# A change to a kernel

A Trainium2 kernel in Tile. Each change is traced through the code before it is run; then its result is given, and at the end why.

## The inputs

From the reference program:

~~~python
D_MODEL = 1024
BATCH = 1
SEQ = 256
DEPTH = 1
CHUNK = 64
SSM_INNER = 1024
SSM_HEAD_DIM = 64
SSM_HEADS = SSM_INNER // SSM_HEAD_DIM
SSM_GROUPS = 2
SSM_STATE = 128
SSM_CONV = 4
SSM_CONV_DIM = SSM_INNER + 2 * SSM_GROUPS * SSM_STATE
LRU_WIDTH = 1024
LRU_BLOCKS = 16
LRU_BLOCK = LRU_WIDTH // LRU_BLOCKS
LRU_CONV = 4
LRU_C = 8.0
FFN_DIM = 3072
FFN_CONV = 3
N_BRANCHES = 2
RMS_EPS = 1e-6
IN_SPLITS = (
    SSM_INNER,
    SSM_INNER + SSM_CONV_DIM,
    SSM_INNER + SSM_CONV_DIM + SSM_HEADS,
    SSM_INNER + SSM_CONV_DIM + SSM_HEADS + LRU_WIDTH,
    SSM_INNER + SSM_CONV_DIM + SSM_HEADS + 2 * LRU_WIDTH,
)
N_IN = SSM_INNER + SSM_CONV_DIM + SSM_HEADS + 2 * LRU_WIDTH + N_BRANCHES * D_MODEL
N_BRANCH = 4
BRANCH_W = D_MODEL // 2
DN_HEADS = 4
DN_DK = BRANCH_W // DN_HEADS
DN_DV = BRANCH_W // DN_HEADS
DN_CHUNK = 64
CONV_W = 4
GM_GROUPS = 4
GM_CH = BRANCH_W // GM_GROUPS
GM_CHUNK = 128
SW_HEADS = 8
SW_KV_HEADS = 2
SW_HD = BRANCH_W // SW_HEADS
def setup_inputs(seed=0):
    out = dict(first_inputs(seed))
    for name, value in second_inputs(seed + 1).items():
        if name != "x":
            out[name + "_2"] = value
    return out
def setup_inputs(seed=0):
    import zlib
    import numpy as np
    out = dict(_drawn_inputs(seed))
    spreads = {}
    factors = {'lru_br': 27.634,
     'lru_bi': 8.0,
     'gate_b': 7.344,
     'ffn_conv_b': 2.719,
     'norm_mem_2': 8.0,
     'gm_norm_2': 15.675,
     'sinks_2': 42.408,
     'a_log_2': 4.158,
     'dt_bias_2': 3.186,
     'dn_norm_2': 8.0,
     'spatial_b_2': 8.0}
    for name, (base, spread) in spreads.items():
        noise = np.random.default_rng([zlib.crc32(name.encode()), seed]).standard_normal(out[name].shape)
        drawn = base * np.exp(spread * noise) if base else spread * noise
        out[name] = __import__('jax').numpy.asarray(drawn.astype(out[name].dtype))
    for name, factor in factors.items():
        out[name] = (out[name] * factor).astype(out[name].dtype)
    return out
~~~

## The kernel

This version passes the check below. Parts that the changes do not touch are left out, as marked.

~~~python
from contextlib import ExitStack
import concourse.bass as bass
import concourse.tile as tile
from concourse import mybir
from concourse._compat import with_exitstack
from concourse.masks import make_identity
F32 = mybir.dt.float32
F32R = mybir.dt.float32r
AF = mybir.ActivationFunctionType
ALU = mybir.AluOpType
AX = mybir.AxisListType
P = 128
S = 256
D = 1024
NT = D // P
HW = 1024
EPS = 1e-6
NEG = -float(2.0**100)
NTP = 5
# ... lines 20 to 57 left out
class Weights:
# ... lines 59 to 61 left out
        self.raw_bufs, self.bufs = raw_bufs, bufs
# ... lines 63 to 84 left out
    def _split(self, n):
        nc = self.nc
        n = min(n, len(self.halves))
        while self.ns < n:
# ... lines 89 to 93 left out
            nc.scalar.copy(hi, raw)
            nc.vector.tensor_tensor(out=lo, in0=raw, in1=hi.bitcast(F32), op=ALU.subtract)
# ... lines 96 to 140 left out
                if n < self.per_tick and name in self.sides and self.ready(self.sides[name][1]):
                    self.step(name)
                    n += 1
@with_exitstack
def two_blocks_kernel(
    ctx: ExitStack,
# ... lines 147 to 152 stand in the diff
    lruw: bass.AP,
    wsT: bass.AP,
    lvl: bass.AP,
    post: bass.AP,
    gbias: bass.AP,
    w_in: bass.AP,
    w_pa: bass.AP,
    w_pb: bass.AP,
    w_o: bass.AP,
    w_mk: bass.AP,
    w_mv: bass.AP,
    w_fu: bass.AP,
    w_fd: bass.AP,
    w_in2: bass.AP,
    w_up2: bass.AP,
    w_o2: bass.AP,
    out: bass.AP,
):
    nc = tc.nc
    cp = ctx.enter_context(tc.tile_pool(name="cp", bufs=1))
    wp = ctx.enter_context(tc.tile_pool(name="wp", bufs=1))
    big = ctx.enter_context(tc.tile_pool(name="big", bufs=1))
    tp = ctx.enter_context(tc.tile_pool(name="tp", bufs=2))
    sm = ctx.enter_context(tc.tile_pool(name="sm", bufs=2))
    pp = ctx.enter_context(tc.tile_pool(name="pp", bufs=4, space=bass.MemoryType.PSUM))
    pm = ctx.enter_context(tc.tile_pool(name="pm", bufs=4, space=bass.MemoryType.PSUM))
    dp = ctx.enter_context(tc.tile_pool(name="dp", bufs=1, space=bass.MemoryType.DRAM))
    def bank(name):
        return pm.tile([P, 512], F32, tag="pm", name=name)
    def pbank(name):
        return pp.tile([P, 512], F32, tag="pp", name=name)
    def act8(tag, name, dt=F32, n=NT):
        return big.tile([P, n, S], dt, tag=tag, name=name)
    def tmp(name, n=512, tag="t", bufs=NTP):
        return tp.tile([P, n], F32, tag=tag, bufs=bufs, name=name)
    def v2(ap):
        return ap.rearrange("p (j t) -> p j t", j=2)
    def v4(ap):
        return ap.rearrange("p (h c) -> p h c", h=4)
    chunks = (
        [w_in[i] for i in range(26)]
        + [w_pa[i] for i in range(4)]
        + [w_pb[i] for i in range(4)]
# ... lines 196 to 206 left out
    X = big.tile([P, 2, D], F32, tag="X", name="X")
    nc.sync.dma_start(X[:, 0, :], x[0:P, :])
    nc.scalar.dma_start(X[:, 1, :], x[P : 2 * P, :])
    pc = cp.tile([P, NCOL], F32, name="pc")
    nc.sync.dma_start(pc, pcol)
    W.load(2)
    wsmall = cp.tile([P, 8, 24], F32, name="wsmall")
    nc.sync.dma_start(wsmall, wsm.rearrange("p (k c) -> p k c", k=8))
    W.load(3)
    pr = cp.tile([P, NROW], F32, name="pr")
    nc.sync.dma_start(pr, prow)
    def col(name, i):
        c = COL[name] + i
        return pc[:, c : c + 1]
    def row(name):
        r = ROW[name]
        return pr[:, r : r + dict(ROWS)[name]]
    ident = cp.tile([P, P], F32, name="ident")
    ident2r = cp.tile([P, 2 * P], F32R, name="ident2r")
# ... lines 226 to 232 stand in the diff
    eps1 = cp.tile([P, 1], F32, name="eps1")
    epsq = cp.tile([P, 1], F32, name="epsq")
    warm = cp.tile([P, 1], F32, name="warm")
    def constants():
        nc.vector.memset(eps1, EPS)
        nc.vector.memset(epsq, EPS * 128.0)
        nc.scalar.sqrt(warm, eps1)
        make_identity(nc, ident)
        nc.gpsimd.memset(one, 1.0)
        nc.gpsimd.affine_select(
            out=triu, in_=one, compare_op=ALU.is_ge, fill=0.0, base=0,
            pattern=[[1, P]], channel_multiplier=-1,
        )
        tril = tmp("tril", P)
        nc.gpsimd.affine_select(
            out=tril, in_=one, compare_op=ALU.is_ge, fill=0.0, base=0,
            pattern=[[-1, P]], channel_multiplier=1,
        )
        for i in range(2):
            nc.vector.tensor_copy(ident2r[:, i * P : (i + 1) * P], ident)
# ... lines 253 to 261 stand in the diff
        nc.vector.tensor_scalar(swmr[:, P : 2 * P], tril, NEG, None, op0=ALU.mult)
    def split(hi, lo, src):
        i = nc.scalar.copy(hi, src)
        nc.vector.tensor_tensor(out=lo, in0=src, in1=hi.bitcast(F32), op=ALU.subtract)
        return i
    def small_w(c0, n, nm):
        a = cp.tile([P, 16 * n + P], F32R, name=f"{nm}a")
# ... lines 269 to 272 left out
    def small_proj(o, hh, hl, a, n, nm):
        pf = bank(f"{nm}f")
# ... lines 275 to 280 left out
        f = sm.tile([P, S], F32, tag="spf", name=f"{nm}_f", bufs=1)
        nc.vector.tensor_copy(f, pf[:, 0:S])
        yield 5
        ps = bank(f"{nm}t")
        for tt in range(2):
            nc.tensor.transpose(ps[:, tt * P : (tt + 1) * P], f[:, tt * P : (tt + 1) * P],
                                ident)
# ... lines 288 to 290 left out
    def rows(o, src, nm, wait):
# ... lines 292 to 296 left out
        pT = bank(nm)
        for tt in range(2):
            nc.tensor.transpose(pT[:, tt * P : (tt + 1) * P], cat[:, tt].bitcast(F32), ident)
# ... lines 300 to 303 left out
    def softplus(o, v, n, nm):
# ... lines 305 to 308 left out
        nc.scalar.activation(e, ab, AF.Exp, scale=-1.0)
        den = sm.tile([P, n], F32, tag="spd", name=f"{nm}_den", bufs=1)
        nc.vector.tensor_scalar(den, e, 2.0, None, op0=ALU.add)
        nc.vector.reciprocal(den, den)
# ... lines 313 to 326 left out
    def proj_fm(name, xh, xl, kouter=False):
        wh, wl = W.next()
        if kouter:
            ps = [pbank(f"{name}_{j}")[:, 0:S] for j in range(2)]
            for k in range(8):
                for j in range(2):
                    f = slice(j * P, (j + 1) * P)
# ... lines 334 to 339 left out
        ps = [b[:, 0:S], b[:, S : 2 * S]]
        for j in range(2):
            f = slice(j * P, (j + 1) * P)
# ... lines 343 to 349 left out
        ps = [[(c0, pbank(f"{name}_{tt}{c0}")) for c0 in range(0, 512, w2[tt])]
              for tt in range(2)]
# ... lines 352 to 374 left out
    def norm_tm(h, src, nm, whole=False):
        ss = sm.tile([P, 2], F32, tag="nss", name=f"{nm}_ss", bufs=4)
        r = sm.tile([P, 1], F32, tag="nr", name=f"{nm}_r", bufs=4)
        if whole:
            nc.scalar.activation(h, src, AF.Square, accum_out=ss[:, 0:1])
            a = nc.scalar.activation(r, ss[:, 0:1], AF.Sqrt, bias=eps1, scale=1.0 / D)
            nc.vector.reciprocal(r, r)
        else:
            sq = tmp(f"{nm}_sq0")
            nc.scalar.activation(sq, src[:, 0:512], AF.Square, accum_out=ss[:, 0:1])
            sq = tmp(f"{nm}_sq1")
            nc.vector.scalar_tensor_tensor(
                sq, in0=src[:, 512:1024], scalar=1.0, in1=src[:, 512:1024], op0=ALU.mult,
                op1=ALU.mult, accum_out=ss[:, 1:2])
            a = rstd(r, ss, 1.0 / D)
        for g in range(2):
            q = slice(g * 512, (g + 1) * 512)
            b = nc.vector.tensor_scalar(h[:, q], src[:, q], r, None, op0=ALU.mult)
        return a, b
    def to_fm(h, hh, hl, wname, nm, wait, each=None):
        banks = [bank(f"{nm}_t{b}") for b in range(4)]
        for tt in range(2):
            for b in range(4):
                for j in range(2):
                    k = 2 * b + j
                    nc.tensor.transpose(banks[b][:, j * S + tt * P : j * S + (tt + 1) * P],
                                        h[:, tt, k * P : (k + 1) * P], ident)
            if tt == 0:
                yield wait
        with tc.high_priority():
            for b in range(4):
                two = [(2 * b + j, banks[b][:, j * S : (j + 1) * S]) for j in range(2)]
                for k, ps in two:
                    nc.scalar.activation(hh[:, k, :], ps, AF.Identity, scale=col(wname, k))
                for k, ps in two:
                    nc.vector.scalar_tensor_tensor(
                        hl[:, k, :], in0=ps, scalar=col(wname, k),
                        in1=hh[:, k, :].bitcast(F32), op0=ALU.mult, op1=ALU.subtract)
                if each:
                    each(b)
    def out_proj(nm, xk, nchunk, i, then, last, before=None):
# ... lines 416 to 418 left out
        O = big.tile([P, 2, D], F32, tag="b0", name=f"{nm}_O")
        ss = sm.tile([P, 2, 3], F32, tag="oss", name=f"{nm}_oss", bufs=1)
        with tc.issue_after(last.ins):
            nc.scalar.sqrt(warm, eps1)
        for g in range(2):
            def done(tt, c0, ps):
# ... lines 425 to 427 left out
                sq = tmp(f"{nm}_osq{g}{tt}{c0}", n)
                nc.scalar.activation(sq, ps, AF.Square, accum_out=ss[:, tt, i : i + 1])
                if i == 1 and n == S:
                    nc.vector.tensor_tensor(out=ss[:, tt, 1:2], in0=ss[:, tt, 0:1],
                                            in1=ss[:, tt, 1:2], op=ALU.add)
                if q.stop == D:
                    r = sm.tile([P, 1], F32, tag="nr", name=f"{nm}_or{tt}", bufs=4)
                    rstd(r, ss[:, tt, i - 1 : i + 1], 1.0 / D)
                nc.vector.tensor_tensor(out=O[:, tt, q], in0=ps, in1=wrow[:, q], op=ALU.mult)
                if q.stop == D:
                    then(tt, O, r)
            yield from proj_tm(f"{nm}{g}", xk, nchunk, done, g == 1, before)
    def add_residual(tt, O, r):
        for g in range(2):
            q = slice(g * 512, (g + 1) * 512)
# ... lines 443 to 445 left out
    def rowbc(o, hi, lo, i):
        nc.tensor.matmul(o, hi[:, i : i + 1].to_broadcast([P, P]), identr,
                         start=True, stop=False)
        nc.tensor.matmul(o, lo[:, i : i + 1].to_broadcast([P, P]), identr,
                         start=False, stop=True)
    def conv(outs, ps, wname, tiles, n, taps, bname=None):
        for o, p, i in zip(outs, ps, tiles):
            w = col(wname, (taps - 1) * n + i)
            if bname is None:
                nc.scalar.activation(o, p, AF.Identity, scale=w)
            else:
                nc.scalar.activation(o, p, AF.Identity, scale=w, bias=col(bname, i))
        for o, p, i in zip(outs, ps, tiles):
            for d in range(1, taps):
                nc.vector.scalar_tensor_tensor(
                    o[:, d:S], in0=p[:, 0 : S - d], scalar=col(wname, (taps - 1 - d) * n + i),
                    in1=o[:, d:S], op0=ALU.mult, op1=ALU.add)
    HH = act8("HH", "HH1", F32R)
    HL = act8("HL", "HL1", F32R)
    wv = Weave(1)
    lamc = COL["lru_lambda"]
    nlam = cp.tile([P, 8], F32, name="nlam")
    sp8 = cp.tile([P, 8], F32, name="sp8")
    nsp8 = cp.tile([P, 8], F32, name="nsp8")
    lw = big.tile([P, 2, 8, P], F32, tag="lw", name="lw")
# ... lines 471 to 478 left out
    def side_dt():
        yield 7
        yield from small_proj(dt, HH, HL, dtab[0], 16, "psd")
        nc.vector.tensor_tensor(
            out=dt, in0=dt, in1=row("ssm_dt_bias").unsqueeze(1).to_broadcast([P, 2, 16]),
# ... lines 484 to 487 left out
        nc.vector.scalar_tensor_tensor(
            adt, in0=dt, scalar=-1.0, in1=ea.unsqueeze(1).to_broadcast([P, 2, 16]),
            op0=ALU.mult, op1=ALU.mult)
        yield 13
        pcs = bank("pcs")
        nc.tensor.matmul(pcs[:, 0:32], triu, adt.rearrange("p t h -> p (t h)"),
                         start=True, stop=True)
        nc.tensor.matmul(pcs[:, 32:48], one, adt[:, 0, :], start=True, stop=True)
        nc.vector.tensor_copy(cs, pcs[:, 0:48])
        yield from rows(csT, cs[:, 0:32].rearrange("p (t h) -> p t h", t=2), "pcT", 5)
        nc.vector.tensor_scalar(ncs, cs[:, 0:32], -1.0, None, op0=ALU.mult)
        nc.vector.tensor_tensor(out=ncb, in0=cs[:, 32:48], in1=cs[:, 0:16], op=ALU.subtract)
# ... lines 500 to 503 left out
    bBC = big.tile([P, 2048], F32, tag="b9", name="bBC")
    BC = bBC[:, 0:1024].rearrange("p (k t) -> p k t", k=4)
    CB = bBC[:, 1024 : 1024 + 768].rearrange("p (g l) -> p g l", g=2)
    XS = act8("b0", "XS")
    XD = big.tile([P, 2, D], F32, tag="b1", name="XD")
    def side_ssd():
        yield ("bc", 9)
        for g in range(2):
            pb = bank(f"pcb{g}")
            Bg = BC[:, g, :]
            Cg = BC[:, 2 + g, :]
            nc.tensor.matmul(pb[:, 128:384], Bg[:, 0:128], Cg, start=True, stop=True)
            nc.tensor.matmul(pb[:, 0:128], Bg[:, 128:256], Cg[:, 128:256],
                             start=True, stop=True)
            nc.vector.tensor_copy(CB[:, g, :], pb[:, 0:384])
# ... lines 519 to 534 stand in the diff
            py = bank(f"py{t}")
            Mh = [Ms.pop(2 * t + j) for j in range(2)]
            for tt in range(2):
                for j in range(2):
                    c = slice(64 * (2 * t + j), 64 * (2 * t + j) + 64)
                    nc.tensor.matmul(
                        py[64 * j : 64 * j + 64, P * tt : S], XD[:, tt, c],
                        Mh[j][:, 128:384] if tt == 0 else Mh[j][:, 0:128],
                        start=tt == 0, stop=tt == 1)
# ... lines 544 to 550 stand in the diff
                pt = bank(f"pxt{p}")
                for tt in range(2):
                    for i in range(2):
                        nc.tensor.transpose(
                            pt[:, tt * S + i * P : tt * S + (i + 1) * P],
                            XS[:, 2 * p + i, tt * P : (tt + 1) * P], ident)
                for tt in range(2):
                    nc.vector.tensor_tensor(
                        out=XD[:, tt, p * S : (p + 1) * S].rearrange("p (h d) -> p h d", d=64),
                        in0=pt[:, tt * S : (tt + 1) * S].rearrange("p (h d) -> p h d", d=64),
                        in1=dt[:, tt, 4 * p : 4 * p + 4].unsqueeze(2).to_broadcast([P, 4, 64]),
                        op=ALU.mult)
                if p == 3:
                    yield ("z", 1)
# ... lines 565 to 572 stand in the diff
    RB = act8("b6", "RB")
    IB = act8("b7", "IB")
    GY = act8("b8", "GY")
    LA = act8("b5", "LA")
    yb = {}
    def side_lru():
        yield ("ssd", 0)
        W.first = True
        for i in range(8):
            yield (f"lx{i // 2}", 5)
            pg = bank(f"pg{i}")
# ... lines 584 to 586 left out
            nc.scalar.activation(RB[:, i, :], pg[:, 0:S], AF.Sigmoid, bias=col("lru_br", i))
            nc.scalar.activation(IB[:, i, :], pg[:, S : 2 * S], AF.Sigmoid,
                                 bias=col("lru_bi", i))
            yield 1
        for hf in range(2):
            q = slice(4 * hf, 4 * hf + 4)
# ... lines 593 to 595 left out
            nc.scalar.activation(LA[:, q, :], RB[:, q, :], AF.Exp, scale=-1.0)
# ... lines 597 to 604 left out
        for hf in range(2):
            q = slice(4 * hf, 4 * hf + 4)
# ... lines 607 to 613 left out
        with tc.issue_after(root.ins):
            for hf in range(2):
                q = slice(4 * hf, 4 * hf + 4)
                nc.scalar.activation(GY[:, q, :], GY[:, q, :], AF.Gelu_apprx_tanh)
        for hf in range(2):
            q = slice(4 * hf, 4 * hf + 4)
            nc.vector.tensor_tensor(out=GY[:, q, :], in0=GY[:, q, :], in1=RB[:, q, :],
                                    op=ALU.mult)
        YBH = act8("b6", "YBH", F32R)
        YBL = act8("b7", "YBL", F32R)
        for hf in range(2):
            q = slice(4 * hf, 4 * hf + 4)
# ... lines 626 to 628 left out
    def side_gn():
# ... lines 630 to 632 left out
        sq = tmp("gnsq")
        for g in range(2):
            for i in range(4 * g, 4 * g + 4, 2):
                q = slice(i, i + 2)
# ... lines 637 to 642 left out
            nc.vector.tensor_tensor(out=sq[:, g * S : (g + 1) * S], in0=SZ[:, 4 * g, :],
                                    in1=SZ[:, 4 * g + 1, :], op=ALU.add)
        yield 8
        pg = bank("pgn")
        for i in range(4):
            nc.tensor.matmul(pg[:, i : i + 1], sq[:, i * P : (i + 1) * P], one[:, 0:1],
                             start=True, stop=True)
        r = sm.tile([P, 4], F32, name="gnr", bufs=1)
        nc.scalar.activation(r, pg[:, 0:4], AF.Sqrt, bias=eps1, scale=1.0 / 512)
        nc.vector.reciprocal(r, r)
# ... lines 653 to 656 left out
        r = bank("pgr")
        for i in range(4):
            rowbc(r[:, i * P : (i + 1) * P], rh, rl, i)
        YAH = act8("b4", "YAH", F32R)
        YAL = act8("b2", "YAL", F32R)
        for i in range(8):
            g = i // 4
            nc.vector.scalar_tensor_tensor(
                XS[:, i, :], in0=XS[:, i, :], scalar=col("ssm_norm", i),
                in1=r[:, g * S : (g + 1) * S], op0=ALU.mult, op1=ALU.mult)
            if i % 2 == 1:
                q = slice(i - 1, i + 1)
                split(YAH[:, q, :], YAL[:, q, :], XS[:, q, :])
        ya["h"], ya["l"] = YAH, YAL
    em = {}
    def side_mem():
        yield ("pa", 0)
# ... lines 674 to 686 stand in the diff
        yield from to_fm(O[0], hh, hl, wname, nm, (f"{nm}1", 6))
    class Merged:
        def __init__(self, src, hi, lo, nm):
            self.src, self.hi, self.lo, self.nm = src, hi, lo, nm
        def ready(self, tt, c):
            wv.add(f"{self.nm}_{c}{tt}", self.turn(tt, c))
        def turn(self, tt, c):
            yield 3
            b = bank(f"{self.nm}b{tt}{c}")
            for k in range(4):
                f = (4 * c + k) * P
                nc.tensor.transpose(b[:, k * P : (k + 1) * P], self.src[:, tt, f : f + P], ident)
            o = (slice(None), slice(4 * c, 4 * c + 4), slice(tt * P, (tt + 1) * P))
            with tc.high_priority():
                self.last = nc.scalar.copy(self.hi[o], v4(b))
                nc.vector.tensor_tensor(out=self.lo[o], in0=v4(b), in1=self.hi[o].bitcast(F32),
                                        op=ALU.subtract)
# ... lines 704 to 706 left out
        def out(self, nm, i, then):
            yield from out_proj(
                nm, lambda k: (self.hi[:, k, :], self.lo[:, k, :]), 2, i, then, self.last,
                lambda c: self.join(c))
    def residual(nm, hold):
        def then(tt, O, r):
            add_residual(tt, O, r)
            W.behind = norm_tm(O[:, tt, :], X[:, tt, :], f"{nm}{tt}")
# ... lines 715 to 717 left out
    def block1(HH, HL):
        for p in (4, 5, 0, 1, 2, 3):
            ps, _ = yield from proj_fm(f"xbc{p}", HH, HL, p == 4)
# ... lines 721 to 726 left out
            if p == 1:
                with tc.issue_after(W.loaded.ins):
                    nc.sync.dma_start(lw, lruw.rearrange("p (a k c) -> p a k c", a=2, k=8))
            yield
        SZ = ya["sz"] = act8("b2", "SZ")
        for p in range(4):
            _, b = yield from proj_fm(f"z{p}", HH, HL)
# ... lines 734 to 736 left out
        for p in range(4):
            ps, _ = yield from proj_fm(f"lx{p}", HH, HL)
# ... lines 739 to 742 left out
        for p in range(4):
            _, b = yield from proj_fm(f"ly{p}", HH, HL)
            nc.scalar.copy(GY[:, 2 * p : 2 * p + 2, :], b)
            if p == 3:
                gb = big.tile([P, 2 * D], F32, tag="lw", name="gb")
                with tc.issue_after(W.loaded.ins):
                    nc.sync.dma_start(gb, gbias)
            yield
        wv.event("ly")
        G = [big.tile([P, 2, D], F32, tag=("b1", "b9")[n], name=f"G{n}") for n in range(2)]
        for i in range(4):
            n, c = divmod(i, 2)
            q = slice(512 * c, 512 * c + 512)
# ... lines 756 to 761 left out
            yield from proj_tm(f"g{i}", lambda k: (HH[:, k, :], HL[:, k, :]), 2, gate)
# ... lines 763 to 766 left out
        MG = big.tile([P, 2, D], F32, tag="b3", name="MG")
        for c in range(2):
            q = slice(512 * c, 512 * c + 512)
            yield from proj_tm(
# ... lines 771 to 776 left out
        M = Merged(MG, act8("b8", "MH", F32R), act8("b2", "ML", F32R), "m1")
# ... lines 778 to 787 left out
        HH = act8("HH", "HH2", F32R)
        HL = act8("HL", "HL2", F32R)
# ... lines 790 to 792 left out
        bKV.append(big.tile([P, 2, 1024], F32, tag="lw", name="bKV"))
# ... lines 794 to 818 left out
        HH = act8("HH", "HH3", F32R)
        HL = act8("HL", "HL3", F32R)
        wv.add("n3", side_next("n3", O, HH, HL, "norm_pre_2"))
        yield from out_proj("fd", lambda k: (FH[k // 8][:, k % 8, :], FL[k // 8][:, k % 8, :]),
                            6, 1, residual("n3", O), last)
        MV = bKV[0][:, 1].rearrange("p (t c) -> p t c", t=2)
        yield from proj_tm("mv", lambda k: (em["h"][:, k, :], em["l"][:, k, :]), 2,
                           lambda tt, _, ps: nc.scalar.copy(MV[:, tt, :], ps))
        yield "n3"
        yield from block2(HH, HL, MK, MV)
    def bc4(ap):
        return ap.unsqueeze(2).to_broadcast([P, 4, P])
    def per4(ap):
        return ap.unsqueeze(1).to_broadcast([P, 4, P])
    def block2(HH, HL, MK, MV):
        lws = big.tile([P, 16, P], F32, tag="b8", name="lws")
# ... lines 835 to 838 left out
        bGS = big.tile([P, 2, 4, S], F32, tag="b0", name="bGS")
        bXV = big.tile([P, 2, 4, S], F32, tag="b2", name="bXV")
        KQ = big.tile([P, 4, 2, S], F32, tag="b3", name="KQ")
        bXY = big.tile([P, 4, 4, P], F32, tag="b4", name="bXY")
        bLA = big.tile([P, 4, 4, P], F32, tag="b5", name="bLA")
        bVO = big.tile([P, 2, 4, S], F32, tag="b6", name="bVO")
        bM = big.tile([P, 2048], F32, tag="b7", name="bM")
        bZ = big.tile([P, 2, 4, S], F32, tag="b9", name="bZ")
        bZ3 = big.tile([P, 4, S], F32, tag="wrow", name="bZ3")
        nc.sync.dma_start(wst, wsT.rearrange("p (g c) -> p g c", g=4))
        nc.sync.dma_start(lvs[:, 0:576], lvl)
        nc.vector.tensor_tensor(
            out=wst, in0=wst, in1=triu.unsqueeze(1).to_broadcast([P, 4, P]), op=ALU.mult)
# ... lines 852 to 856 left out
        VT = [v4(bVO[:, 1].rearrange("p h t -> p (h t)")[:, tt * 512 : (tt + 1) * 512])
              for tt in range(2)]
        OT = bVO[:, 0].rearrange("p (c h) (i t) -> p c (h i) t", c=2, i=2)
        QE = v4(bM[:, 0:512])
        KD = v4(bM[:, 512:1024])
# ... lines 862 to 864 left out
        EE = [bLA[:, 2], bLA[:, 3]]
# ... lines 866 to 875 left out
        rn = sm.tile([P, 2, 2, 4], F32, name="rn", bufs=1)
        wk = sm.tile([P, 2, 4], F32, name="wk", bufs=1)
        def side_decay():
            yield ("dn00", 0)
            yield from small_proj(ba, HH, HL, baab[0], 8, "psb")
            nc.scalar.activation(beta, ba[:, :, 0:4], AF.Sigmoid)
            nc.vector.tensor_tensor(
                out=gg, in0=ba[:, :, 4:8],
                in1=row("dt_bias_2").unsqueeze(1).to_broadcast([P, 2, 4]), op=ALU.add)
            ggf = gg.rearrange("p t h -> p (t h)")
            softplus(ggf, ggf, 8, "spdn")
            nc.vector.scalar_tensor_tensor(
                gg, in0=gg, scalar=-1.0, in1=ea2.unsqueeze(1).to_broadcast([P, 2, 4]),
                op0=ALU.mult, op1=ALU.mult)
            yield 9
            pgc = bank("pgc")
            nc.tensor.matmul(pgc[:, 0:8], triu, ggf, start=True, stop=True)
            nc.tensor.matmul(pgc[:, 8:12], one, gg[:, 0, :], start=True, stop=True)
            nc.vector.tensor_copy(gc, pgc[:, 0:12])
            gcT = sm.tile([P, S], F32R, name="gcT", bufs=1)
            ngc = sm.tile([P, 8], F32, name="ngc", bufs=1)
            nc.vector.tensor_scalar(ngc, gc[:, 0:8], -1.0, None, op0=ALU.mult)
            nc.vector.tensor_tensor(out=kds, in0=gc[:, 8:12], in1=gc[:, 0:4], op=ALU.subtract)
            nc.scalar.activation(kds, kds, AF.Exp)
            nc.scalar.activation(e1, gc[:, 4:8], AF.Exp)
            nc.vector.tensor_scalar(neg1, e1, -1.0, None, op0=ALU.mult)
            yield from rows(gcT, gc[:, 0:8].rearrange("p (c h) -> p c h", c=2), "pgT", 9)
# ... lines 903 to 917 stand in the diff
            LA8 = bLA[:, 0:2].rearrange("p c h l -> p (c h) l")
            XI8 = bXY[:, 0:2].rearrange("p c h l -> p (c h) l")
            dl = dp.tile([8, 4, 32, 32], F32, name="dl")
            dx = dp.tile([8, 4, 32, 32], F32, name="dx")
            lb = bXY[:, 2:4].rearrange("p a h (b l) -> p (a h b) l", l=32)
            xb = bM[:, 0:256].rearrange("p (i k) -> p i k", k=8)
            ta = bM[:, 256:512].rearrange("p (i k) -> p i k", k=8)
            eng = nc.gpsimd
            for b in range(4):
                r = slice(32 * b, 32 * b + 32)
# ... lines 928 to 930 left out
            for g in range(4):
                q = slice(32 * g, 32 * g + 32)
                eng.affine_select(out=xb[q], in_=xb[q], compare_op=ALU.not_equal, fill=1.0,
                                  base=-8 * g, pattern=[[1, 32], [-1, 8]],
                                  channel_multiplier=0)
                eng.dma_start(lb[q], dl.rearrange("c b s l -> (c b) s l"))
            for j in range(31):
                n = 31 - j
                t = ta[:, 0:n, :]
                eng.tensor_tensor(
                    out=t, in0=xb[:, j : j + 1, :].to_broadcast([P, n, 8]),
                    in1=lb[:, j, j + 1 : 32].unsqueeze(2).to_broadcast([P, n, 8]),
                    op=ALU.mult)
                eng.tensor_tensor(out=xb[:, j + 1 : 32, :], in0=xb[:, j + 1 : 32, :], in1=t,
                                  op=ALU.subtract)
            for g in range(4):
                eng.dma_start(
                    dx[:, :, :, 8 * g : 8 * g + 8].rearrange("c b i k -> (c b) i k"),
                    xb[32 * g : 32 * g + 32])
            for b in range(4):
                r = slice(32 * b, 32 * b + 32)
# ... lines 952 to 969 stand in the diff
            nc.vector.reciprocal(rq, rq)
            nc.vector.reciprocal(wk, sk)
            nc.vector.tensor_tensor(out=wk, in0=wk, in1=wk, op=ALU.mult)
            nc.vector.tensor_tensor(out=wk, in0=wk, in1=beta, op=ALU.mult)
            pk = bank("pkd")
            for h in range(4):
                nc.tensor.transpose(pk[:, h * P : (h + 1) * P], KQ[:, h, 0, 0:P], ident)
            nc.vector.tensor_tensor(out=KD, in0=v4(pk), in1=bc4(kds), op=ALU.mult)
            yield ("dn21", 7)
            for tt in range(2):
                pv = bank(f"pvt{tt}")
                for h in range(4):
                    nc.tensor.transpose(
                        pv[:, h * P : (h + 1) * P], VF[:, h, tt * P : (tt + 1) * P], ident)
                nc.vector.tensor_tensor(out=VT[tt], in0=v4(pv), in1=bc4(sk[:, tt, :]),
                                        op=ALU.mult)
            yield 1
            for c in range(2):
                t = slice(c * P, (c + 1) * P)
                for p in range(2):
                    pk = bank(f"pkk{c}{p}")
# ... lines 991 to 994 left out
                    for j in range(2):
                        h = 2 * p + j
                        nc.vector.scalar_tensor_tensor(
                            LT[c][:, h, :], in0=pk[:, j * S : j * S + P],
                            scalar=wk[:, c, h : h + 1], in1=EE[c][:, h, :],
                            op0=ALU.mult, op1=ALU.mult)
                    e = EE[c][:, 2 * p : 2 * p + 2, :]
# ... lines 1002 to 1008 stand in the diff
                return ap.rearrange("p h (b a i) -> p h b a i", a=2, i=1 << l)[:, :, :, 0, :]
            Ts = [None, None]
            for l in range(5, 7):
                for c in range(2):
                    pt = bank(f"pit{l}{c}")
                    k, m = (slice(0, P),) * 2 if l < 6 else (slice(0, 64), slice(64, P))
                    for h in range(4):
                        nc.tensor.matmul(pt[m, h * 64 : (h + 1) * 64], LT[c][k, h, m],
                                         even(XI[c][k, h, :], l), start=True, stop=True)
                    Ts[c] = tmp(f"T{l}{c}", S, tag="T", bufs=2)
                    nc.vector.tensor_tensor(
                        out=v4(Ts[c][m]), in0=v4(pt[m, 0:S]),
                        in1=lv[m, l, :].unsqueeze(1).to_broadcast([m.stop - m.start, 4, 64]),
                        op=ALU.mult)
                    py = bank(f"piy{l}{c}")
                    for h in range(4):
                        nc.tensor.transpose(py[:, h * P : (h + 1) * P], XI[c][:, h, :], ident)
                    nc.scalar.copy(YI[c], v4(py))
                    yield 2
                for c in range(2):
                    px = bank(f"pix{l}{c}")
                    for h in range(4):
                        T = Ts[c][:, h * 64 : (h + 1) * 64]
                        o = px[:, h * 64 : (h + 1) * 64]
                        if l < 6:
                            nc.tensor.matmul(o, YI[c][:, h, :], T, start=True, stop=True)
                        else:
                            nc.tensor.matmul(o[0:64], T[64:P], YI[c][64:P, h, 64:P],
# ... lines 1037 to 1041 left out
                    else:
                        y = YI[c][0:64, :, 64:P]
                        nc.vector.tensor_tensor(out=y, in0=y, in1=v4(px[0:64, 0:S]),
                                                op=ALU.add)
                    yield 2
            def solve(c):
                ps = bank(f"pvn{c}")
# ... lines 1049 to 1051 left out
                nc.vector.tensor_tensor(out=VT[c], in0=v4(ps), in1=bc4(wk[:, c, :]),
                                        op=ALU.mult)
            oss = sm.tile([P, 2, 4], F32, name="oss2", bufs=1)
            def squares(c):
                sq = v4(tmp(f"osq{c}"))
                nc.scalar.square(sq, OT[:, c, :, :])
                nc.vector.tensor_reduce(oss[:, c, :], sq, axis=AX.X, op=ALU.add)
            solve(0)
            yield 4
            pS = bank("pS")
# ... lines 1062 to 1065 left out
            nc.scalar.copy(S1, v4(pS))
            po = bank("po0")
            for h in range(4):
                nc.tensor.matmul(po[:, h * P : (h + 1) * P], EE[0][:, h, :], VT[0][:, h, :],
                                 start=True, stop=True)
            nc.scalar.copy(OT[:, 0, :, :], v4(po))
            squares(0)
            yield 4
            pr1 = bank("pr1")
# ... lines 1075 to 1081 left out
            pq1 = bank("pq1")
# ... lines 1083 to 1085 left out
            nc.vector.tensor_tensor(out=QE, in0=v4(pq1), in1=bc4(e1), op=ALU.mult)
# ... lines 1087 to 1089 left out
            po = bank("po1")
            for h in range(4):
                nc.tensor.matmul(po[:, h * P : (h + 1) * P], EE[1][:, h, :], VT[1][:, h, :],
                                 start=True, stop=True)
            nc.vector.tensor_tensor(out=OT[:, 1, :, :], in0=v4(po), in1=QE, op=ALU.add)
# ... lines 1095 to 1104 left out
        def side_spatial():
            yield ("gv", 0)
            for tt in range(2):
                gss = sm.tile([P, 2], F32, tag="gss", name=f"gss{tt}")
                for g in range(2):
                    sq = tmp(f"gsq{tt}{g}", S)
                    nc.scalar.activation(sq, GV[:, tt, g * S : (g + 1) * S], AF.Square,
                                         accum_out=gss[:, g : g + 1])
# ... lines 1113 to 1133 left out
        def side_window():
# ... lines 1135 to 1153 left out
            def soft(hd, ps):
# ... lines 1155 to 1162 left out
                nc.scalar.activation(PB[:, 0:128], ps[:, 0:128], AF.Exp, bias=mx[:, 0:1],
                                     scale=0.125, accum_out=su[:, 0:1])
                nc.scalar.activation(PB[:, 128:384], ps[:, 128:384], AF.Exp, bias=mx[:, 1:2],
                                     scale=0.125, accum_out=su[:, 1:2])
# ... lines 1167 to 1175 left out
            def turn(hd):
                PB = PBs.pop(hd)
                pt = bank(f"pst{hd}")
# ... lines 1179 to 1207 left out
        def side_memory():
# ... lines 1209 to 1211 left out
            def scores(h):
# ... lines 1213 to 1222 left out
                for tt in range(2):
                    nc.scalar.activation(PB[:, tt, :], ps[:, tt * S : (tt + 1) * S], AF.Exp,
                                         bias=mx[:, tt : tt + 1], scale=xsc,
                                         accum_out=su[:, tt : tt + 1])
# ... lines 1227 to 1231 left out
            def turn(h):
                PB = PBs.pop(h)
                pt = bank(f"pxt2{h}")
# ... lines 1235 to 1263 left out
            y = big.tile([P, 2, 4, S], F32R, tag=("b4", "b5", "lw")[n - 1],
                         name=f"yhl{n}")
# ... lines 1266 to 1269 left out
        def branch0():
# ... lines 1271 to 1273 left out
            for p in range(2):
                q = slice(2 * p, 2 * p + 2)
                pt = bank(f"pot{p}")
# ... lines 1277 to 1329 left out
        for n in (3, 2, 1, 0):
            if n == 0:
                yield "spatial"
            for p in range(2):
                _, b = yield from proj_fm(f"z2{n}{p}", HH, HL)
                nc.scalar.copy(Z[n][:, 2 * p : 2 * p + 2, :], b)
# ... lines 1336 to 1340 left out
        for n in order:
            if n == 0:
                wv.add("y0", branch0())
            G2 = big.tile([P, 2, D], F32, tag="b1", name=f"G2{n}")
            for c in range(2):
                yield from proj_tm(
# ... lines 1347 to 1349 left out
            if n == 3:
                yield "decay"
                yield "delta"
                MG = big.tile([P, 2, D], F32, tag="b3", name="MG2")
# ... lines 1354 to 1364 left out
            if n == order[-1]:
                M = Merged(MG, act8("HH", "MH2", F32R), act8("HL", "ML2", F32R), "m2")
            for c in range(2):
                q = slice(512 * c, 512 * c + 512)
                def done(tt, _, ps):
# ... lines 1370 to 1373 left out
                    t = tmp(f"mg2{n}{c}{tt}")
                    nc.vector.tensor_tensor(out=t, in0=ps, in1=g, op=ALU.mult)
                    nc.vector.tensor_tensor(out=m, in0=m, in1=t, op=ALU.add)
                    if n == order[-1]:
                        M.ready(tt, c)
                yield from proj_tm(
                    f"up{n}{c}", lambda k: (yhl[n][:, 0, k, :], yhl[n][:, 1, k, :]), 1, done)
        yield from M.join(0)
        def store(tt, O, r):
            for g in range(2):
                q = slice(g * 512, (g + 1) * 512)
# ... lines 1385 to 1388 left out
        yield from M.out("o2", 2, store)
    bKV = []
    def program():
        h0 = big.tile([P, 2, D], F32, tag="b2", name="h0")
        with tc.manual_schedule(engines={nc.scalar.engine, nc.vector.engine}):
            constants()
            for tt in range(2):
                norm_tm(h0[:, tt, :], X[:, tt, :], f"n1{tt}", True)
            W.split(1)
            for _ in to_fm(h0, HH, HL, "mix_pre_norm", "n1", 0,
# ... lines 1399 to 1405 left out
        yield from block1(HH, HL)
    with tc.manual_schedule(engines={nc.tensor.engine}):
        wv.add("dt", side_dt())
        wv.add("ssd", side_ssd())
        wv.add("gn", side_gn())
        wv.add("lru", side_lru())
        wv.add("mem", side_mem())
# ... lines 1413 to 1419 stand in the diff
    import numpy as np
    def a(name):
        return np.asarray(inp[name])
    def tiles(w, width=256):
        k, n = w.shape
        kt = HW // width
        v = w.reshape(k // (2 * kt * P), 2, kt, P, n // width, width)
        return np.ascontiguousarray(v.transpose(4, 0, 1, 3, 2, 5)).reshape(-1, 2, P, HW)
# ... lines 1428 to 1433 stand in the diff
    d["gbias"] = np.broadcast_to(a("gate_b")[0].reshape(1, 2 * D), (P, 2 * D))
    parts = []
    for name, n in COLS:
        v = a(name)[0]
        if name == "ssm_d":
            v = np.repeat(v, 64)
        c = cols(np.ascontiguousarray(v).reshape(-1))
        assert c.shape == (P, n), (name, c.shape)
        parts.append(c)
    d["pcol"] = np.ascontiguousarray(np.concatenate(parts, axis=1))
    rows = np.concatenate([a(name)[0].reshape(-1) for name, _ in ROWS])
    d["prow"] = np.ascontiguousarray(np.broadcast_to(rows[None, :], (P, NROW)))
    w = a("w_in")[0]
    wz, wx, wdt, wy, wlx, wg = np.split(w, [1024, 2560, 2576, 3600, 4624], axis=1)
    xbc = tiles(wx)[[4, 5, 0, 1, 2, 3]]
    d["w_in"] = np.concatenate([xbc, tiles(wz), tiles(wlx), tiles(wy), tiles(wg, 512)])
    d["w_pa"] = tiles(a("w_proj_ssm")[0], 512)
    d["w_pb"] = tiles(a("w_proj_lru")[0], 512)
# ... lines 1452 to 1456 left out
    d["w_fu"] = np.stack([fu[:12], fu[12:]], axis=1).reshape(24, 2, P, HW)
# ... lines 1458 to 1461 left out
    for name, n in (("q", 512), ("k", 512), ("v", 512), ("dz", 512), ("ba", 8), ("gu", 512),
                    ("gv", 512), ("gz", 512), ("sq", 512), ("skv", 256), ("sz", 512),
# ... lines 1464 to 1466 left out
    heads = [0, 4, 1, 5, 2, 6, 3, 7]
    def perm(m, axis):
        shape = m.shape[:axis] + (8, 64) + m.shape[axis + 1 :]
        return np.take(m.reshape(shape), heads, axis=axis).reshape(m.shape)
    w2["sq"] = perm(w2["sq"], 1)
    w2["sz"] = perm(w2["sz"], 1)
    g = tiles(w2["g"], 512).reshape(4, 4, 2, P, HW)
    d["w_in2"] = np.concatenate(
        [tiles(w2[n], 512 if n == "gv" else 256)
         for n in ("k", "q", "v", "xq", "sq", "skv", "gv", "gu", "xz", "sz", "gz", "dz")]
# ... lines 1477 to 1481 left out
    d["wsm"] = np.ascontiguousarray(
        np.concatenate([wdt, w2["ba"]], axis=1).reshape(8, P, 24).transpose(1, 0, 2)
    ).reshape(P, 8 * 24)
# ... lines 1485 to 1490 left out
    d["lruw"] = lw.reshape(P, 2 * 8 * P)
    d["wsT"] = np.ascontiguousarray(a("spatial_w_2")[0].transpose(2, 0, 1)).reshape(P, 4 * P)
    i = np.arange(P)
    lv = []
    for l in range(7):
# ... lines 1496 to 1498 left out
        if l == 0:
            m0 = m.T
    d["lvl"] = np.concatenate(lv + [m0], axis=1).astype(np.float32)
    return {k: np.ascontiguousarray(d[k]) for k in _ARGS}
def kernel(**inputs):
    import numpy as np
    import concourse.bacc as bacc
    from concourse.bass_utils import run_bass_kernel_spmd
# ... lines 1507 to 1514 left out
    args.append(nc.dram_tensor("out_0_dram", (S, D), F32, kind="ExternalOutput").ap())
# ... lines 1516 to 1518 left out
    return np.asarray(r.results[0]["out_0_dram"]).reshape(1, S, D)
~~~

## The check

Each version is built for the chip and then run in the instruction-level simulator with its race detector on. The run must end, and the outputs must be finite and agree with the reference within bounds. A version can fail by a data race, a semaphore race, a deadlock, NaN or inf, wrong values, a read of memory that it has not written, or a refusal by the build. The simulator fills memory that was never written with NaN and refuses most reads of bytes that still belong to an earlier tile. Tile gives a tile its slot at its first write; tiles of one tag take their slots in the order in which the code first writes them, while other ready work may be reordered; a deadlock over slots is found when the kernel is built.

## Change 1, to the kernel above

~~~diff
--- before.py
+++ after.py
@@ -147,6 +147,7 @@
     tc: tile.TileContext,
     x: bass.AP,
     mem: bass.AP,
+    memT: bass.AP,
     pcol: bass.AP,
     prow: bass.AP,
     wsm: bass.AP,
@@ -226,7 +227,6 @@
     identr = ident2r[:, 0:P]
     one = cp.tile([P, P], F32, name="one1")
     triu = cp.tile([P, P], F32, name="triu")
-    low2r = cp.tile([P, 2 * P], F32R, name="low2r")
     sel16 = cp.tile([P, 16], F32R, name="sel16")
     sel4 = cp.tile([P, 4], F32R, name="sel4")
     swmr = cp.tile([P, 3 * P], F32R, name="swmr")
@@ -253,9 +253,6 @@
         for sel, n in ((sel16, 16), (sel4, 4)):
             nc.vector.tensor_tensor(out=sel, in0=ident[:, 0:n], in1=ident[:, n : 2 * n],
                                     op=ALU.add)
-        for i in range(2):
-            nc.vector.tensor_scalar(low2r[:, i * P : (i + 1) * P], triu, -NEG, NEG,
-                                    op0=ALU.mult, op1=ALU.add)
         for i in (0, 2):
             nc.vector.tensor_scalar(swmr[:, i * P : (i + 1) * P], tril, -NEG, NEG,
                                     op0=ALU.mult, op1=ALU.add)
@@ -519,16 +516,19 @@
             yield 1
         yield ("dt", 2)
         Ms = {}
+        MB = big.tile([P, 5, 384], F32, tag="b4", name="MB")
         def decay(h):
             pe = bank(f"pe{h}")
             nc.tensor.matmul(pe[:, 0:384], sel16[:, h : h + 1].to_broadcast([P, P]), csT,
-                             start=True, stop=False)
-            nc.tensor.matmul(pe[:, 0:256], identr, low2r, start=False, stop=True)
-            M = tmp(f"M{h}", 384, tag="pt", bufs=4)
+                             start=True, stop=True)
+            M = MB[:, h % 5, :]
             nc.scalar.activation(
                 M[:, 0:128], pe[:, 0:128], AF.Exp, bias=ncs[:, 16 + h : 17 + h])
             nc.scalar.activation(M[:, 128:256], pe[:, 128:256], AF.Exp, bias=ncs[:, h : h + 1])
             nc.scalar.activation(M[:, 256:384], pe[:, 256:384], AF.Exp, bias=ncb[:, h : h + 1])
+            v = M[:, 0:256].rearrange("p (b l) -> p b l", b=2)
+            nc.gpsimd.affine_select(out=v, in_=v, compare_op=ALU.is_ge, fill=0.0, base=0,
+                                    pattern=[[0, 2], [1, P]], channel_multiplier=-1)
             nc.vector.tensor_tensor(out=M, in0=M, in1=CB[:, h // 8, :], op=ALU.mult)
             Ms[h] = M
         def heads(t):
@@ -544,7 +544,7 @@
             nc.vector.scalar_tensor_tensor(
                 XS[:, t, :], in0=XS[:, t, :], scalar=col("ssm_d", t), in1=py[:, 0:S],
                 op0=ALU.mult, op1=ALU.add)
-        for h in range(-4, 18):
+        for h in range(-4, 20):
             if h < 0:
                 p = h + 4
                 yield (f"xs{p}", 7)
@@ -565,8 +565,8 @@
                 continue
             if h < 16:
                 decay(h)
-            if h >= 2 and h % 2 == 1:
-                heads((h - 3) // 2)
+            if h >= 4 and h % 2 == 0:
+                heads((h - 4) // 2)
             yield 1
         wv.event("ssd")
     XC = act8("b3", "XC")
@@ -674,13 +674,36 @@
         MEM = big.tile([P, 2, D], F32, tag="b1", name="MEM")
         for tt in range(2):
             nc.sync.dma_start(MEM[:, tt, :], mem[tt * P : (tt + 1) * P, :])
+        MT = act8("b0", "MT")
+        for g in range(2):
+            nc.sync.dma_start(MT[:, 4 * g : 4 * g + 4, :],
+                              memT[g].rearrange("p (k t) -> p k t", k=4))
         yield 2
         EH = act8("b4", "EH", F32R)
         EL = act8("b5", "EL", F32R)
+        rm = sm.tile([P, 2], F32, name="rm", bufs=1)
         for tt in range(2):
-            norm_tm(MEM[:, tt, :], MEM[:, tt, :], f"mem{tt}")
-        yield 10
-        yield from to_fm(MEM, EH, EL, "norm_mem_2", "mem", 1)
+            nc.scalar.activation(MEM[:, tt, :], MEM[:, tt, :], AF.Square,
+                                 accum_out=rm[:, tt : tt + 1])
+        nc.scalar.activation(rm, rm, AF.Sqrt, bias=eps1, scale=1.0 / D)
+        nc.vector.reciprocal(rm, rm)
+        yield 8
+        ps = bank("prm")
+        for tt in range(2):
+            nc.tensor.matmul(ps[:, tt * P : (tt + 1) * P], rm[:, tt : tt + 1].to_broadcast([P, P]),
+                             ident, start=True, stop=True)
+        rmb = MEM[:, 0, 0:S]
+        nc.scalar.copy(rmb, ps[:, 0:S])
+        for k in range(8):
+            w = col("norm_mem_2", k)
+            if k % 2 == 0:
+                q = slice(k, k + 2)
+                nc.gpsimd.tensor_tensor(out=MT[:, q, :], in0=MT[:, q, :],
+                                        in1=rmb.unsqueeze(1).to_broadcast([P, 2, S]), op=ALU.mult)
+            nc.scalar.activation(EH[:, k, :], MT[:, k, :], AF.Identity, scale=w)
+            nc.vector.scalar_tensor_tensor(
+                EL[:, k, :], in0=MT[:, k, :], scalar=w, in1=EH[:, k, :].bitcast(F32),
+                op0=ALU.mult, op1=ALU.subtract)
         em["h"], em["l"] = EH, EL
     def side_next(nm, O, hh, hl, wname):
         yield (f"{nm}0", 6)
@@ -903,15 +926,16 @@
             yield 2
             for c in range(2):
                 pe = bank(f"pdE{c}")
-                nc.tensor.matmul(v4(pe), identr, low2r[:, 0:P].unsqueeze(1).to_broadcast(
-                    [P, 4, P]), start=True, stop=False)
                 for h in range(4):
                     nc.tensor.matmul(pe[:, h * P : (h + 1) * P],
                                      sel4[:, h : h + 1].to_broadcast([P, P]),
-                                     gcT[:, c * P : (c + 1) * P], start=False, stop=h == 3)
+                                     gcT[:, c * P : (c + 1) * P], start=True, stop=True)
                 for h in range(4):
                     nc.scalar.activation(EE[c][:, h, :], pe[:, h * P : (h + 1) * P], AF.Exp,
                                          bias=ngc[:, 4 * c + h : 4 * c + h + 1])
+                nc.gpsimd.affine_select(
+                    out=EE[c], in_=EE[c], compare_op=ALU.is_ge, fill=0.0, base=0,
+                    pattern=[[0, 4], [1, P]], channel_multiplier=-1)
                 yield 1
         sqs = {}
         def diagonal():
@@ -952,18 +976,21 @@
                 eng.dma_start(XI8[r, :, r], dx[:, b].rearrange("c i k -> i c k"))
         def side_delta():
             for a in range(2):
-                for p in range(2):
-                    yield (f"dn{a}{p}", 10)
-                    sq = sqs[a, p]
-                    pss = bank(f"pss{a}{p}")
-                    for j in range(2):
-                        for tt in range(2):
-                            i = 2 * j + tt
-                            nc.tensor.matmul(pss[:, i : i + 1], sq[:, j, tt * P : (tt + 1) * P],
-                                             one[:, 0:1], start=True, stop=True)
-                    nc.vector.tensor_copy(
-                        rn[:, a, :, 2 * p : 2 * p + 2],
-                        pss[:, 0:4].rearrange("p (j t) -> p t j", j=2))
+                yield (f"dn{a}1", 10)
+                pss = bank(f"pss{a}")
+                for h in range(4):
+                    nc.tensor.matmul(pss[32 * h : 32 * h + 32, 0:S], one[:, 0:32],
+                                     sqs[a, h // 2][:, h % 2, :], start=True, stop=True,
+                                     tile_position=(0, 32 * h))
+                f = sm.tile([P, S], F32, tag="spf", name=f"ss{a}", bufs=1)
+                nc.vector.tensor_copy(f, pss[:, 0:S])
+                yield 3
+                pst = bank(f"psst{a}")
+                for tt in range(2):
+                    t = slice(tt * P, (tt + 1) * P)
+                    nc.tensor.transpose(pst[:, t], f[:, t], ident)
+                nc.vector.tensor_copy(
+                    rn[:, a], pst[:, 0:S].rearrange("p (t h c) -> p t h c", t=2, c=32)[:, :, :, 0])
             sk, rq = rn[:, 0], rn[:, 1]
             nc.scalar.activation(sk, sk, AF.Sqrt, bias=eps1)
             nc.scalar.activation(rq, rq, AF.Sqrt, bias=epsq, scale=128.0)
@@ -1002,7 +1029,7 @@
                     nc.vector.tensor_tensor(out=e, in0=v2(pk)[:, :, P:S], in1=e, op=ALU.mult)
                     yield 1
             diagonal()
-            yield 30
+            yield 44
             def even(ap, l):
                 return ap.rearrange("p (b a i) -> p b a i", a=2, i=1 << l)[:, :, 0, :]
             def even4(ap, l):
@@ -1413,7 +1440,7 @@
         wv.run(program())
     assert not wv.sides
 _ARGS = (
-    "x", "mem", "pcol", "prow", "wsm", "lruw", "wsT", "lvl", "post", "gbias", "w_in", "w_pa", "w_pb",
+    "x", "mem", "memT", "pcol", "prow", "wsm", "lruw", "wsT", "lvl", "post", "gbias", "w_in", "w_pa", "w_pb",
     "w_o", "w_mk", "w_mv", "w_fu", "w_fd", "w_in2", "w_up2", "w_o2",
 )
 def _layout(inp):
@@ -1428,6 +1455,7 @@
     def cols(v):
         return v.reshape(-1, P).T
     d = {"x": a("x")[0], "mem": a("mem_2")[0]}
+    d["memT"] = d["mem"].T.reshape(2, 4, P, S).transpose(0, 2, 1, 3).reshape(2, P, 4 * S)
     d["post"] = np.stack([
         np.broadcast_to(a(n)[0][None, :], (P, D))
         for n in ("mix_post_norm", "ffn_post_norm", "norm_post_2")])
~~~

### Trace

1. The diff, hunk by hunk.
- New DRAM input `memT`, shape [2, 128, 1024], added to `_ARGS` and `_layout`.
- `low2r` is removed with its two `tensor_scalar` writes. It held 0 where `triu` is 1 and `NEG` elsewhere.
- SSD `decay`: the mask matmul into `pe[:, 0:256]` goes, and the first matmul gets `stop=True`. `M` becomes a slice of `MB` [P, 5, 384] on tag `b4`. A GpSimd `affine_select` zeroes part of `M[:, 0:256]` after the Exp.
- SSD loop runs to 20, and `heads` moves to even h from 4.
- `side_mem`: `MT` on tag `b0`, `rm` [P, 2], bank `prm`, `rmb`, GpSimd multiplies, new writes of `EH` and `EL`.
- `side_decay`: the mask matmul into `pdE{c}` goes, four `start=True` matmuls remain, and `affine_select` acts on `EE[c]` after the Exp.
- `side_delta`: column-tiled sums into `pss{a}`, `f` on tag `spf`, transposes into `psst{a}`, a copy into `rn[:, a]`.
- `yield 30` becomes `yield 44`, which is pacing only.

2. Remaining users of `low2r`. The printed uses were the two mask matmuls, both removed. The printed constants `swmr` and `tril` do not depend on it. Tile generates the semaphores, so the removed instructions carried no hand-written waits. `pe` is still ordered by the matmul's write and the activations' reads.

3. Slots of `MB`. `decay(h)` writes slot h % 5, and `heads(t)` runs at h = 2t + 4, after `decay(h)` in the same trip.
- h = 4: `decay(4)` writes slot 4, and `heads(0)` reads slots 0 and 1.
- h = 5: `decay(5)` overwrites slot 0, already read.
- h = 6: `decay(6)` writes slot 1, and `heads(1)` reads slots 2 and 3.
- h = 8: `decay(8)` writes slot 3, and `heads(2)` reads M4 and M5 in slots 4 and 0. Slot 0 is next written at h = 10.
- h = 18: `heads(7)` reads M14 and M15 in slots 4 and 0. h = 19 does nothing.

M(2t) is overwritten at h = 2t + 5 and M(2t+1) at 2t + 6, both after the read at 2t + 4. All eight `heads` run. `MB` is 5·384·4 = 7680 bytes, inside the 8192 of tag `b4`. The next `b4` tile, `YAH`, is written from `XS`, which `heads` finishes first.

4. Does the select keep the same triangle? `triu` is built with `pattern=[[1, P]], channel_multiplier=-1, is_ge`, which keeps l − p ≥ 0. The new select uses `[[0, 2], [1, P]]` with the same multiplier. It keeps l ≥ p in each 128-column block and fills 0 below. The operand `M` is in SBUF, which GpSimd can reach. The values after the select equal the old exp(NEG + …) = 0.

5. What does the Exp see before the select? Previously `pe[:, 0:256]` held cs[l] − 2^100 for l < p, so the Exp gave 0. Now `nc.scalar.activation(M[:, 128:256], pe[:, 128:256], AF.Exp, bias=ncs[:, h : h + 1])` computes exp(cs[l] − cs[p]) on all 128×128 entries.
- `adt` is −dt·`ea`, never positive, and `cs` is its prefix sum through `triu`, so cs falls along the tile.
- For l < p the argument is the sum of |adt| over steps l+1 to p, which is positive.
- fp32 exp overflows above about 88.7. For p = 127, l = 0 there are 127 terms, so a mean |adt| above 0.70 overflows.

The lines that form `ea` and the draw of the SSM dt bias and log-rate are left out, so this site cannot be sized from printed numbers. The same delta-rule site can be sized better, in step 6.

6. `side_decay`. The PSUM side comes first. Four matmuls with `start=True` write disjoint column ranges of one bank. The Trainium skill, "PSUM — Partial Sum Buffer", states that the first-matmul flag clears only the written-bits of the bank, not the data. Each group is a single matmul, so all four results stand.

Now the values. `EE[c][:, h, :]` = exp(gc[l] − gc[p]), with `gg` = −softplus(ba + `dt_bias_2`)·`ea2`, again never positive. For l < p the argument is a sum of up to 127 positive terms.
- The inputs multiply `a_log_2` by 4.158 and `dt_bias_2` by 3.186.
- The line forming `ea2` is left out. By its name and its use as a positive rate it is the exponential of `a_log_2`. A base rate A then becomes A^4.158: A = 2 gives about 18, A = 8 about 5,700, and A = 16 about 100,000.
- A more negative bias shrinks softplus. A bias of −3 becomes −9.6, giving about 7e-5. The term `ba` is a projection of the normalised activations and adds a spread of order 1, which raises some tokens.
- With softplus 7e-5 and rate 5,700, each step is 0.4 and 127 steps give about 50. With rate 100,000 each step is 7 and 13 steps pass 88.7.

The base draws are left out, so overflow is probable, not certain. It needs only one head of 4 here, or one of 16 in step 5. Where it happens, the activation writes +inf into `M` or `EE` in SBUF. The `affine_select` then reads that tensor and replaces those entries with 0, so the outputs could stay finite. The inf still exists on the way, which the check counts. In `decay`, the multiply by `CB` comes after the select, so no inf·0 arises there.

7. `side_mem`.
- `memT[g][p, k·256 + t]` = mem[t, (4g + k)·128 + p], so `MT[:, 4g + k, :]` is feature-major.
- The two `Square` activations write `rm[:, 0:1]` and `rm[:, 1:2]` through `accum_out` before the Sqrt.
- `lhsT` = `rm[:, tt]` broadcast gives out[m, n] = rm[n, tt], and both operands are F32.
- `rmb` overwrites `MEM[:, 0, 0:256]` after its Square.
- k = 0 scales `MT[:, 0:2]`, k = 6 scales 6:8, and each slice is scaled once before its reads.

On tags: `b0` goes `XS`, then `MT`, then the `O` of `out_proj`. `MT` is loaded after event `pa`. `XS` is last read for `YAH`. `MT` is released only once `EH` (`b4`, after `YAH`) and `EL` (`b5`) are written. The lines that decide when `YAH` is last read against the write of `O` are left out. `YAH` feeds `w_pa`, ahead of the merge, so no cycle shows in the printed lines.

8. `side_delta`.
- `pss[32h : 32h + 32, 0:256]` with `tile_position=(0, 32h)` matches the output's start partition. The Trainium skill, "TensorE: Matmul & The Clock Gate", requires that match and lists 96 as a valid position.
- The four writes cover all 128 partitions, one quadrant each, so `f` reads written bytes only.
- After the transpose, pst[tok, tt·128 + 32h] is the sum for head h, and `rn[:, a]` is [P, 2, 4] in order (t, h), as before.
- Both `sqs[a, 0]` and `sqs[a, 1]` must now be live at `dn{a}1`. Their allocation is left out. With two or more slots on their tag, two live tiles fit.
- Tag `spf` has one slot. `small_proj`'s `f` follows `dn00` and `ss0` follows `dn01`, each released by its own transposes.

9. Weighing. The indexing, slots and layouts close on printed lines. A slot deadlock on `b0` or `spf`, or a refusal of the strided `rn` copy or the tiled matmul, would come first at build time, but no printed line shows one. The remaining fault is the unmasked Exp. It does not depend on the schedule, only on the data. The first site is `decay` in block 1, and the second is `EE` with the inflated `a_log_2`. The version is expected to build and then produce inf in the Exp output before the select clears it.

Verdict before the run: it produces NaN or inf (chance of passing: 33 in 100).

### Result

The version produced NaN or inf.

~~~text
NonfiniteError: dt.float32@pe6_1184_set:[[512, 128], [1, 128]]_acted has 665 nonfinite elements, 4.058837890625%
~~~

## Trying a fix

Step 5 found this fault. `pe6` is the bank of `decay(6)`; 665 of 128 × 128 entries, 4.06 percent, came out nonfinite from a block's unmasked `AF.Exp`. The argument needs a ceiling of 0 before the Exp, here and, by step 6, at `EE`; the later selects can stay.

~~~diff
--- before.py
+++ after.py
@@ -523,7 +523,9 @@
                              start=True, stop=True)
             M = MB[:, h % 5, :]
-            nc.scalar.activation(
-                M[:, 0:128], pe[:, 0:128], AF.Exp, bias=ncs[:, 16 + h : 17 + h])
-            nc.scalar.activation(M[:, 128:256], pe[:, 128:256], AF.Exp, bias=ncs[:, h : h + 1])
+            nc.vector.tensor_scalar(M[:, 0:128], pe[:, 0:128], ncs[:, 16 + h : 17 + h], 0.0,
+                                    op0=ALU.add, op1=ALU.min)
+            nc.vector.tensor_scalar(M[:, 128:256], pe[:, 128:256], ncs[:, h : h + 1], 0.0,
+                                    op0=ALU.add, op1=ALU.min)
+            nc.scalar.activation(M[:, 0:256], M[:, 0:256], AF.Exp)
             nc.scalar.activation(M[:, 256:384], pe[:, 256:384], AF.Exp, bias=ncb[:, h : h + 1])
             v = M[:, 0:256].rearrange("p (b l) -> p b l", b=2)
@@ -932,6 +934,8 @@
                                      gcT[:, c * P : (c + 1) * P], start=True, stop=True)
                 for h in range(4):
-                    nc.scalar.activation(EE[c][:, h, :], pe[:, h * P : (h + 1) * P], AF.Exp,
-                                         bias=ngc[:, 4 * c + h : 4 * c + h + 1])
+                    nc.vector.tensor_scalar(EE[c][:, h, :], pe[:, h * P : (h + 1) * P],
+                                            ngc[:, 4 * c + h : 4 * c + h + 1], 0.0,
+                                            op0=ALU.add, op1=ALU.min)
+                nc.scalar.activation(EE[c], EE[c], AF.Exp)
                 nc.gpsimd.affine_select(
                     out=EE[c], in_=EE[c], compare_op=ALU.is_ge, fill=0.0, base=0,
~~~

Kept entries have arguments at or below 0 apart from rounding, so the minimum leaves them alone; discarded entries give at most 1 and the selects still zero them. No tile or bank is added. The remaining risks are a fault in the later hunks, `side_mem` or `side_delta`, that the early stop hid, and a shift in the schedule. Passing is likely. Chance of passing: 83 in 100.

The patched version passed the check.

The run confirms that a ceiling of 0 before the Exp cures the overflow while the selects, `MB` and the removal of `low2r` all stay; the patched version was not run on a chip. The bias additions of the masked blocks and of `EE` move from ScalarE to VectorE as separate instructions; that of `M[:, 256:384]` stays in its activation. That kept arguments lie at or below 0 rests on `ea` and `ea2` being positive, and the lines that form them are left out; the pass agrees with it. The clamp at `EE` was not tested alone, so the pass does not show that this site overflowed without it.

## Why change 1 failed

The rule comes from the message: an activation result with nonfinite elements stops the run, even if a later instruction overwrites them.

Before the change, the `low2r` matmul put `NEG` into the argument ahead of the Exp, so masked entries gave 0. By the code, the `affine_select` fills the overflowed entries with 0 before the multiply by `CB`, so likely only the checker objects; not run on a chip.

The trace in hindsight. Step 5 decided it, and step 9 rightly put `decay` first. Step 5 left its site unsized because the lines for `ea` and the draws are left out; the result settles that it overflows, at head 6. Step 6 guessed that `ea2` is the exponential of `a_log_2` and used assumed base values; the failing run stopped before it could test that site, and the patched version bounds its argument. Steps 7 and 8 rested in part on left-out lines for `b0` and `sqs`; the patched version keeps those hunks and passes.

To carry over. When a causal mask moves from an additive large negative term before an Exp to a select after it, bound the Exp's argument on the masked entries: a difference of cumulative decays is positive there, and its Exp overflows fp32 above about 88.7.
